# A change to a kernel

A Trainium2 kernel in Tile. Each change is traced through the code before it is run; then its result is given, and at the end why.

## The inputs

From the reference program:

~~~python
D_MODEL = 2048
BATCH = 1
SEQ = 256
DEPTH = 1
HEAD_DIM = 128
A_HEADS = 4
A_QK_DIM = 64
A_V_DIM = 2 * A_QK_DIM
B_HEADS = 4
C_HEADS = 6
C_PATTERNS = ((128, 1), (512, 4), (2048, 16))
BLOCK = 128
D_FF = 4 * D_MODEL
N_BRANCH = 3
EPS = 1e-6
NEG_INF = -1e30
A_QK_W = A_HEADS * 2 * A_QK_DIM
A_WIDTH = A_HEADS * A_V_DIM
B_WIDTH = B_HEADS * HEAD_DIM
C_WIDTH = C_HEADS * HEAD_DIM
PROJ_SPLITS = (A_QK_W, A_QK_W, A_WIDTH,
               B_WIDTH, B_WIDTH, B_WIDTH, B_HEADS,
               C_WIDTH, C_WIDTH, C_WIDTH,
               N_BRANCH * D_MODEL)
IN_COLS = sum(PROJ_SPLITS)
kernel_name = "hybrid_diff_fox_dilated_gated_block"
_drawn_inputs = setup_inputs
def setup_inputs(seed: int = 0) -> dict:
    key = jax.random.key(seed)
    ks = jax.random.split(key, 24)
    def nrm(k, shape, scale):
        return jax.random.normal(k, shape, jnp.float32) * scale
    def gain(k, shape):
        return 1.0 + 0.02 * jax.random.normal(k, shape, jnp.float32)
    return {
        "x": nrm(ks[0], (BATCH, SEQ, D_MODEL), 1.0),
        "g_mix_norm": gain(ks[1], (DEPTH, D_MODEL)),
        "w_in": nrm(ks[2], (DEPTH, D_MODEL, IN_COLS), D_MODEL ** -0.5),
        "b_forget": 2.0 + 0.1 * jax.random.normal(ks[3], (DEPTH, B_HEADS), jnp.float32),
        "b_gate": nrm(ks[4], (DEPTH, N_BRANCH * D_MODEL), 0.02),
        "g_q_a": gain(ks[5], (DEPTH, A_QK_DIM)),
        "g_k_a": gain(ks[6], (DEPTH, A_QK_DIM)),
        "lam_q1": nrm(ks[7], (DEPTH, A_QK_DIM), 0.1),
        "lam_k1": nrm(ks[8], (DEPTH, A_QK_DIM), 0.1),
        "lam_q2": nrm(ks[9], (DEPTH, A_QK_DIM), 0.1),
        "lam_k2": nrm(ks[10], (DEPTH, A_QK_DIM), 0.1),
        "g_sub_a": gain(ks[11], (DEPTH, A_V_DIM)),
        "g_q_b": gain(ks[12], (DEPTH, HEAD_DIM)),
        "g_k_b": gain(ks[13], (DEPTH, HEAD_DIM)),
        "g_q_c": gain(ks[14], (DEPTH, HEAD_DIM)),
        "g_k_c": gain(ks[15], (DEPTH, HEAD_DIM)),
        "w_up_a": nrm(ks[16], (DEPTH, A_WIDTH, D_MODEL), A_WIDTH ** -0.5),
        "w_up_b": nrm(ks[17], (DEPTH, B_WIDTH, D_MODEL), B_WIDTH ** -0.5),
        "w_up_c": nrm(ks[18], (DEPTH, C_WIDTH, D_MODEL), C_WIDTH ** -0.5),
        "w_out": nrm(ks[19], (DEPTH, D_MODEL, D_MODEL), D_MODEL ** -0.5),
        "g_ffn_norm": gain(ks[20], (DEPTH, D_MODEL)),
        "w_ff_in": nrm(ks[21], (DEPTH, D_MODEL, D_FF), D_MODEL ** -0.5),
        "w_ff_out": nrm(ks[22], (DEPTH, D_FF, D_MODEL), D_FF ** -0.5),
    }
def setup_inputs(seed=0):
    import zlib
    import numpy as np
    out = dict(_drawn_inputs(seed))
    spreads = {}
    factors = {'g_mix_norm': 3.327,
     'b_forget': 3.795,
     'b_gate': 8.0,
     'g_q_a': 6.769,
     'g_k_a': 6.814,
     'lam_k1': 30.632,
     'lam_q2': 21.847,
     'lam_k2': 32.165,
     'g_sub_a': 19.815,
     'g_q_b': 8.0,
     'g_k_b': 8.0,
     'g_q_c': 8.0,
     'g_k_c': 8.0,
     'g_ffn_norm': 3.374,
     'lam_q1': 8.0}
    for name, (base, spread) in spreads.items():
        noise = np.random.default_rng([zlib.crc32(name.encode()), seed]).standard_normal(out[name].shape)
        drawn = base * np.exp(spread * noise) if base else spread * noise
        out[name] = __import__('jax').numpy.asarray(drawn.astype(out[name].dtype))
    for name, factor in factors.items():
        out[name] = (out[name] * factor).astype(out[name].dtype)
    return out
~~~

## The kernel

This version passes the check below. Parts that the changes do not touch are left out, as marked.

~~~python
import math
from collections import deque
from contextlib import ExitStack
import numpy as np
import concourse.bass as bass
import concourse.tile as tile
from concourse import mybir
from concourse._compat import with_exitstack
F32 = mybir.dt.float32
F32R = mybir.dt.float32r
AF = mybir.ActivationFunctionType
ALU = mybir.AluOpType
AX = mybir.AxisListType
PSUM = bass.MemoryType.PSUM
P = 128
S = 256
DM = 2048
KT = DM // P
DFF = 4 * DM
AH, BH, CH = 4, 4, 6
EPS = 1e-6
NEG = -1e30
LAM_INIT = 0.8 - 0.6 * math.exp(0.0)
# ... lines 24 to 26 left out
PROJ_STRIPS = [
# ... lines 28 to 32 left out
GATE_STRIPS = [[(G0 + b * DM + c * 512, 512)] for c in range(4) for b in range(3)]
COL_STRIPS = [[(c * 512, 512)] for c in range(4)]
GA = 2
SH = 3
K1, K2 = [0, 1, 4], [2, 3, 5]
SUBS = [(0, 2), (2, 1)]
NREST = KT // GA - SH
def _order(*parts):
    return [(p, i) if p != "n" else "n" for p in parts for i in range(len(SUBS) if p != "n" else 1)]
UNIT = _order("B11", "T2", "n", "n", "T3", "n", "T1", "n", "B21", "n", "T4", "n", "B22", "n", "n", "n", "n")
UNIT_LATE = _order("n", "n", "n", "n", "n", "B11", "T2", "T3", "n", "T1", "n", "B21", "n", "T4", "B22", "n", "n")
UNIT_NORMAL = [(kg, c) for kg in range(SH, KT // GA) for c in range(2)]
V_MIX, V_FFN = 0, 16
V_QA, V_KA, V_SUB, V_QB, V_KB, V_QC, V_KC = range(32, 39)
NVEC = 39
def _strip_width(strip):
    return sum(n for _, n in strip)
def _blocked(mat, strips, g):
    k = mat.shape[0]
    out = []
    for strip in strips:
        sub = np.concatenate([mat[:, c:c + n] for c, n in strip], axis=1) if len(strip) > 1 else \
            mat[:, strip[0][0]:strip[0][0] + strip[0][1]]
        n = sub.shape[1]
        out.append(np.ascontiguousarray(sub.reshape(k // (P * g), g, P, n).transpose(0, 2, 1, 3)).reshape(-1))
    return np.concatenate(out)
def _units(mat, orders):
    w = mat.reshape(KT, P, -1, 2, 512)
    out = []
    for u, order in enumerate(orders):
        block = lambda kts, c: out.append(np.ascontiguousarray(w[kts, :, u, c].transpose(1, 0, 2)).reshape(-1))
        rest = iter(UNIT_NORMAL)
        for k in order:
            if k == "n":
                kg, c = next(rest)
                block([GA * kg + g for g in range(GA)], c)
            elif k == ("B11", 0):
                for kts, c in ((K1, 0), (K2, 1), (K1, 1), (K2, 0)):
                    block(kts, c)
    return np.concatenate(out)
@with_exitstack
def tile_block(ctx: ExitStack, tc: tile.TileContext, io):
    nc = tc.nc
    const = ctx.enter_context(tc.tile_pool(name="const", bufs=1))
    wp = ctx.enter_context(tc.tile_pool(name="wp", bufs=4))
    ps_acc = ctx.enter_context(tc.tile_pool(name="ps_acc", bufs=4, space=PSUM))
    ps_tp = ctx.enter_context(tc.tile_pool(name="ps_tp", bufs=2, space=PSUM))
    ps_sc = ctx.enter_context(tc.tile_pool(name="ps_sc", bufs=2, space=PSUM))
    ident = const.tile([P, P], F32, name="ident")
    tri = const.tile([P, 2 * P], F32, name="tri")
    vecs = const.tile([P, NVEC], F32, name="vecs")
    maskb = const.tile([P, 2 * P], F32, name="maskb")
    bf = const.tile([P, BH], F32, name="bf")
    lamv = const.tile([P, 4, 64], F32, name="lamv")
    expo = const.tile([P, 8], F32, name="expo")
    stat = const.tile([P, 2, 4], F32, name="stat")
    rstd = const.tile([P, 2], F32, name="rstd")
    lam = const.tile([P, 1], F32, name="lam")
    gsub = const.tile([P, 1], F32, name="gsub")
    stat2 = const.tile([P, 2, 4], F32, name="stat2")
    nc.scalar.dma_start(vecs, io["vecs"])
    nc.gpsimd.memset(expo, -0.5)
    nc.scalar.copy(stat2.rearrange("p a b -> p (a b)"), expo)
    def vcol(i):
        return vecs[:, i:i + 1]
    posts, attn = deque(), deque()
    def step(queue):
        try:
            next(queue[0][1])
        except StopIteration:
            queue.popleft()
    def pump():
        for queue in (posts, attn):
            if queue:
                step(queue)
    def drain(queue, label):
        while any(l == label for l, _ in queue):
            step(queue)
    plan = deque()
    for strip in PROJ_STRIPS:
        plan.extend([("w_proj", GA, _strip_width(strip))] * (KT // GA))
    plan.extend([("w_gate", GA, 512)] * (4 * KT // GA))
    for c in range(4):
        for name, nk in (("w_up_a", AH), ("w_up_b", BH), ("w_up_c", CH)):
            plan.extend([(name, GA, 512)] * (nk // GA))
        plan.extend([("w_gate", GA, 512)] * (min(3, 8 - 3 * c) * KT // GA))
    plan.extend([("w_out", GA, 512)] * (4 * KT // GA))
    def plan_units(name, orders=(UNIT, UNIT)):
        for order in orders:
            plan.extend((name, GA, 512) if k == "n" else (name, k) for k in order)
    for q in range(4):
        if q == 0:
            plan.extend([("w_ff_in", GA, 512)] * (4 * KT // GA))
            plan_units("w_ff_out", (UNIT_LATE, UNIT))
        else:
            plan_units("w_ff_in")
            plan_units("w_ff_out")
    offs = {}
    last_load = [None]
    pool = [None]
    ahead = deque()
    def wload(name, g, n, pieces=1, between=None):
        off = offs.get(name, 0)
        size = P * g * n
        offs[name] = off + size
        src = io[name][off:off + size].rearrange("(p g n) -> p g n", p=P, g=g)
        raw = wp.tile([P, g, n], F32, tag="raw", name="raw")
        hi = wp.tile([P, g, n], F32R, tag="whi", name="whi")
        lo = wp.tile([P, g, n], F32R, tag="wlo", name="wlo")
        for i in range(pieces):
            gs = slice(i * g // pieces, (i + 1) * g // pieces)
            if between and i:
                between()
            last_load[0] = nc.sync.dma_start(raw[:, gs, :], src[:, gs, :]).ins
        for i in range(pieces):
            gs = slice(i * g // pieces, (i + 1) * g // pieces)
            nc.scalar.copy(hi[:, gs, :], raw[:, gs, :])
            nc.vector.tensor_tensor(lo[:, gs, :], raw[:, gs, :], hi[:, gs, :].bitcast(F32), op=ALU.subtract)
        return hi, lo
    blocks = {}
    def uload(name, which):
        def block():
            off = offs.get(name, 0)
            size = P * SH * 512
            offs[name] = off + size
            raw = pool[0].tile([P, SH, 512], F32, tag="sraw", name="sraw")
            last_load[0] = nc.sync.dma_start(
                raw, io[name][off:off + size].rearrange("(p g n) -> p g n", p=P, g=SH)).ins
            return raw
        b = blocks
        if which == ("B11", 0):
            b.update({k: block() for k in ("B11", "B22", "B12", "B21")})
        elif which == ("T2", 0):
            b["T3"] = b.pop("B12")
            nc.vector.tensor_tensor(b["T3"], b["B22"], b["T3"], op=ALU.subtract)
            b["T2"] = pool[0].tile([P, SH, 512], F32, tag="sraw", name="sraw")
            nc.vector.tensor_tensor(b["T2"], b["B11"], b["T3"], op=ALU.add)
        elif which == ("T1", 0):
            b["T1"] = b.pop("B11")
            nc.vector.tensor_tensor(b["T1"], b["B22"], b["T2"], op=ALU.subtract)
        elif which == ("T4", 0):
            b["T4"] = b.pop("T2")
            nc.vector.tensor_tensor(b["T4"], b["B21"], b["T4"], op=ALU.subtract)
        g0, n = SUBS[which[1]]
        hi = wp.tile([P, n, 512], F32R, tag="whi", name="whi")
        lo = wp.tile([P, n, 512], F32R, tag="wlo", name="wlo")
        split_into(hi, lo, b[which[0]][:, g0:g0 + n])
        return hi, lo
    def load(dst, src):
        with tc.issue_after(last_load[0]):
            nc.sync.dma_start(dst, src)
    def wahead(depth=2, **how):
        while plan and len(ahead) <= depth:
            what = plan.popleft()
            ahead.append((what, wload(*what, **how) if len(what) == 3 else uload(*what)))
    def wnext(*what):
        wahead()
        got, tiles = ahead.popleft()
        assert got == what, (got, what)
        return tiles
    def strip_rows(name, n, nkt, xh, xl, before=None):
        acc = [ps_acc.tile([P, 512], F32, tag="acc", name="acc") for _ in range(2)]
        for kg in range(0, nkt, GA):
            if before:
                before(kg // GA)
            hi, lo = wnext(name, GA, n)
            for t in range(2):
                for xs, ws, first, last in ((xh, hi, True, False), (xl, hi, False, False), (xh, lo, False, True)):
                    for g in range(GA):
                        kt = kg + g
                        nc.tensor.matmul(
                            acc[t][:, :n], lhsT=xs(kt, t), rhs=ws[:, g, :],
                            start=(first and kt == 0), stop=(last and kt == nkt - 1),
                        )
            pump()
        return acc
    def split_into(hi, lo, src, scale=None):
        if scale is None:
            nc.scalar.copy(hi, src)
            nc.vector.tensor_tensor(lo, src, hi.bitcast(F32), op=ALU.subtract)
        else:
            nc.scalar.activation(hi, src, AF.Copy, scale=scale)
            nc.vector.scalar_tensor_tensor(lo, src, scale, hi.bitcast(F32), op0=ALU.mult, op1=ALU.subtract)
    def unit(name, sums, xh, xl, early, late, order=UNIT):
        bank, r = {}, {}
        home = {"B21": (0, 0), "T4": (0, 1), "B22": (1, 0)}
        tiles = deque(UNIT_NORMAL)
        def passes(acc, x, ws, n, first, last):
            for i, (hl, w) in enumerate(((0, ws[0]), (1, ws[0]), (0, ws[1]))):
                for g in range(n):
                    nc.tensor.matmul(acc, lhsT=x(hl, g), rhs=w[:, g, :],
                                     start=(first and i == 0 and g == 0), stop=(last and i == 2 and g == n - 1))
        def rest(c, t):
            fresh = (c, t) not in r
            if fresh:
                r[c, t] = ps_acc.tile([P, 512], F32, tag="acc", name="acc")
            return r[c, t], fresh
        for what in order:
            if what == "n":
                ws = wnext(name, GA, 512)
                kg, c = tiles.popleft()
                for t in range(2):
                    acc, fresh = rest(c, t)
                    passes(acc, lambda hl, g: (xh, xl)[hl](kg * GA + g, t), ws, GA, fresh, kg == KT // GA - 1)
                if kg == KT // GA - 1:
                    for t in range(2):
                        late(c, t, r[c, t])
            else:
                ws = wnext(name, what)
                k, (g0, n) = what[0], SUBS[what[1]]
                if k in home:
                    acc, fresh = rest(*home[k])
                else:
                    fresh = k not in bank
                    if fresh:
                        pool_, tag = (ps_sc, "sc") if len(bank) < 2 else (ps_tp, "tp")
                        bank[k] = pool_.tile([P, 512], F32, tag=tag, name="pp")
                    acc = bank[k]
                end = what[1] == len(SUBS) - 1
                passes(acc, lambda hl, g: sums[k](hl, g0 + g), ws, n, fresh, end and k not in home)
                if k == "T1" and end:
                    early(bank["B11"], bank["T2"], bank["T3"], bank["T1"])
            pump()
    mid = ExitStack()
    act = mid.enter_context(tc.tile_pool(name="act", bufs=1))
    xT = act.tile([P, KT, 2, S], F32R, name="xT")
    oT = act.tile([P, AH + BH + CH, 2, S], F32R, name="oT")
    att = ExitStack()
    ap = att.enter_context(tc.tile_pool(name="att", bufs=2))
    def xload(j, step=2):
        xt = ap.tile([P, 2, S], F32, tag="qk", name="xt", bufs=5)
        for i in range(0, 2, step):
            nc.sync.dma_start(xt[:, i:i + step, :], io["xT"][:, 2 * j + i:2 * j + i + step, :])
            for kt in range(2 * j + i, 2 * j + i + step):
                split_into(xT[:, kt, 0, :], xT[:, kt, 1, :], xt[:, kt - 2 * j, :], vcol(V_MIX + kt))
            if step == 1 and i == 0:
                yield
    def x_stats(i):
        c, t = i // 2, i % 2
        xr = ap.tile([P, 512], F32, tag="z", name="xr", bufs=4)
        load(xr, io["x"][t * P:(t + 1) * P, c * 512:(c + 1) * 512])
        sq = ap.tile([P, 512], F32, tag="sq", name="sq", bufs=1)
        nc.scalar.activation(sq, xr, AF.Square, accum_out=stat[:, t, c:c + 1])
        if i == 7:
            ss = ap.tile([P, 8], F32, tag="ss", name="ss", bufs=4)
            nc.vector.tensor_reduce(ss[:, 0:2], stat, axis=AX.X, op=ALU.add)
            nc.gpsimd.tensor_scalar(ss[:, 0:2], ss[:, 0:2], 1.0 / DM, EPS, op0=ALU.mult, op1=ALU.add)
            nc.gpsimd.tensor_tensor(rstd, ss[:, 0:2], expo[:, 0:2], op=ALU.pow)
    def small_things():
        load(ident, io["consts"][:, 0:P])
        load(tri, io["consts"][:, P:3 * P])
        load(maskb, io["consts"][:, 3 * P:5 * P])
        load(bf, io["b_forget"].to_broadcast([P, BH]))
        load(lamv.rearrange("p a b -> p (a b)"), io["lam"].to_broadcast([P, 256]))
        nc.vector.tensor_scalar(gsub, vcol(V_SUB), 1.0 - LAM_INIT, None, op0=ALU.mult)
        lp = ap.tile([P, 2, 64], F32, tag="lp", name="lp", bufs=1)
        nc.vector.tensor_tensor(lp, lamv[:, 0:2, :], lamv[:, 2:4, :], op=ALU.mult)
        ls = ap.tile([P, 8], F32, tag="ss", name="ls", bufs=4)
        nc.vector.tensor_reduce(ls[:, 0:2], lp, axis=AX.X, op=ALU.add)
        nc.scalar.activation(ls[:, 2:4], ls[:, 0:2], AF.Exp)
        nc.vector.tensor_tensor(lam, ls[:, 2:3], ls[:, 3:4], op=ALU.subtract)
        nc.vector.tensor_scalar(lam, lam, LAM_INIT, None, op0=ALU.add)
    def rows_of(tl):
        return (lambda kt, t: tl[:, kt, 0, t * P:(t + 1) * P]), (lambda kt, t: tl[:, kt, 1, t * P:(t + 1) * P])
    xh, xl = rows_of(xT)
    def pow_rsqrt(dst, src, nh, d):
        nc.gpsimd.tensor_scalar(src, src, 1.0 / d, EPS, op0=ALU.mult, op1=ALU.add)
        nc.gpsimd.tensor_tensor(dst, src, expo[:, :nh], op=ALU.pow)
    def qk_post(zs, d, parts, dst):
        nh = 512 // d
        rns = {}
        def stats(t):
            sq = ap.tile([P, 512], F32, tag="sq", name="sq", bufs=1)
            nc.vector.tensor_tensor(sq, zs[t], zs[t], op=ALU.mult)
            ss = ap.tile([P, 8], F32, tag="ss", name="ss", bufs=4)
            nc.vector.tensor_reduce(ss[:, :nh], sq.rearrange("p (h d) -> p h d", d=d), axis=AX.X, op=ALU.add)
            rns[t] = ap.tile([P, 8], F32, tag="rn", name="rn", bufs=4)
            pow_rsqrt(rns[t][:, :nh], ss[:, :nh], nh, d)
        def norm(t):
            zh = zs[t].rearrange("p (h d) -> p h d", d=d)
            nc.vector.tensor_tensor(zh, zh, rns[t][:, :nh, None].to_broadcast([P, nh, d]), op=ALU.mult)
        def turn(t):
            tp = ps_tp.tile([P, 4, P], F32, tag="tp", name="tp")
            for i in range(4):
                nc.tensor.transpose(tp[:, i, :], zs[t][:, i * P:(i + 1) * P], ident)
            for lo_, hi_, col in parts:
                nc.scalar.activation(dst[:, lo_:hi_, t * P:(t + 1) * P], tp[:, lo_:hi_, :], AF.Copy, scale=vcol(col))
# ... lines 320 to 329 left out
    def evac_rows(acc, n, tag="z", bufs=4):
        zs = []
        for t in range(2):
            z = ap.tile([P, 512], F32, tag=tag, name="zs", bufs=bufs)
            nc.scalar.activation(z[:, :n], acc[t][:, :n], AF.Copy, scale=rstd[:, t:t + 1])
            zs.append(z)
        return zs
    def qk_strip(d, parts, label):
        acc = strip_rows("w_proj", 512, KT, xh, xl)
        drain(posts, label)
        zs = evac_rows(acc, 512)
        dst = ap.tile([P, 4, S], F32, tag="qk", name="qk", bufs=5)
        posts.append((label, qk_post(zs, d, parts, dst)))
        return dst
    def v_strip(n):
        acc = strip_rows("w_proj", n, KT, xh, xl)
        v = ap.tile([P, 2, 512], F32, tag="v", name="v", bufs=3)
        nv = min(n, 512) if n != 260 else 256
        for t in range(2):
            nc.scalar.activation(v[:, t, :nv], acc[t][:, :nv], AF.Copy, scale=rstd[:, t:t + 1])
        return v, acc
    def softmax_unit(scs, bias, scale, nks):
        outs = []
        mx = ap.tile([P, 4], F32, tag="mx", name="mx", bufs=4)
        sm = ap.tile([P, 4], F32, tag="sm", name="sm", bufs=4)
        rc = ap.tile([P, 4], F32, tag="rc", name="rc", bufs=4)
        for j, (sc, b, nk) in enumerate(zip(scs, bias, nks)):
            s = ap.tile([P, 2, S], F32, tag="s", name="s", bufs=4)
# ... lines 358 to 370 left out
    def attend_a(q, k, v):
        tab = ap.tile([P, 6, S], F32, tag="tab", name="tab", bufs=2)
        load(tab[:, 0:AH, :].rearrange("p a b -> p (a b)"),
                            io["consts"][:, 5 * P:5 * P + AH * S])
        osb = [ap.tile([P, AH, P], F32, tag="o", name="o", bufs=2) for _ in range(2)]
        yield
        for hp in range(2):
            for b in range(2):
                nk = P * (b + 1)
                scs = [ps_sc.tile([P, 2, S], F32, tag="sc", name="sc") for _ in range(2)]
# ... lines 381 to 393 left out
                tp = ps_tp.tile([P, 2, 2, P], F32, tag="tp", name="tp")
# ... lines 395 to 397 left out
                pT = ap.tile([P, 2, 2, P], F32, tag="pT", name="pT", bufs=3)
                nc.scalar.copy(pT[:, :, :b + 1, :], tp[:, :, :b + 1, :])
                yield
                po = ps_sc.tile([P, 2, P], F32, tag="sc", name="po")
# ... lines 402 to 408 left out
        for b in range(2):
            sq = ap.tile([P, 512], F32, tag="sq", name="sq", bufs=1)
            of = osb[b].rearrange("p h d -> p (h d)")
            nc.vector.tensor_tensor(sq, of, of, op=ALU.mult)
            ss = ap.tile([P, 8], F32, tag="ss", name="ss", bufs=4)
            nc.vector.tensor_reduce(ss[:, :AH], sq.rearrange("p (h d) -> p h d", d=P), axis=AX.X, op=ALU.add)
            rn = ap.tile([P, 8], F32, tag="rn", name="rn", bufs=4)
# ... lines 416 to 419 left out
            tp = ps_tp.tile([P, AH, P], F32, tag="tp", name="tp")
# ... lines 421 to 425 left out
    def attend_bc(qa, ka, va, bias, heads, base):
        for u in range(heads // 2):
            hs = (2 * u, 2 * u + 1)
            s0 = ps_sc.tile([P, 2, S], F32, tag="sc", name="sc")
            s1 = ps_sc.tile([P, 2, S], F32, tag="sc", name="sc")
# ... lines 431 to 440 left out
            for i in range(2):
                tp = ps_tp.tile([P, 4, P], F32, tag="tp", name="tp")
# ... lines 443 to 445 left out
                pT = ap.tile([P, 4, P], F32, tag="pT", name="pT", bufs=3)
# ... lines 447 to 449 left out
            po = ps_sc.tile([P, 2, S], F32, tag="sc", name="po")
# ... lines 451 to 456 left out
    def attend_c(q0, qk1, k2, v0, v1):
        tab = ap.tile([P, 6, S], F32, tag="tab", name="tab", bufs=2)
        c0 = 5 * P + AH * S
        load(tab.rearrange("p a b -> p (a b)"), io["consts"][:, c0:c0 + CH * S])
        yield
        yield from attend_bc(
            lambda h: q0[:, h, :] if h < 4 else qk1[:, h - 4, :],
            lambda h: qk1[:, 2 + h, :] if h < 2 else k2[:, h - 2, :],
            lambda h, t: (v0 if h < 4 else v1)[:, t, (h % 4) * P:(h % 4 + 1) * P],
            lambda h: (tab[:, h:h + 2, P:], tab[:, h:h + 2, :]),
            CH, AH + BH,
        )
    nf = const.tile([P, 2, BH], F32, name="nf")
    nq = const.tile([P, 2, BH], F32, name="nq")
    ss2 = const.tile([P, 2], F32, name="ss2")
    const.tile([P, 104], F32, name="fill")
    def forget(zf):
        w = [ap.tile([P, 2, BH], F32, tag=f"fw{i}", name="fw", bufs=1) for i in range(5)]
# ... lines 475 to 491 left out
        pn = ps_sc.tile([P, 2, BH], F32, tag="sc", name="pn")
# ... lines 493 to 498 left out
    def attend_b(q, k, v):
        t1 = ap.tile([P, 6, S], F32, tag="tab", name="tab", bufs=2)
        t0 = ap.tile([P, BH, P], F32, tag="tab0", name="tab0", bufs=1)
        for hp in range(2):
            nfb = ap.tile([P, 2, 2, P], F32, tag="sq", name="nfb", bufs=1)
            nc.vector.tensor_copy(nfb, nf[:, :, 2 * hp:2 * hp + 2, None].to_broadcast([P, 2, 2, P]))
            yield
            pn = ps_sc.tile([P, 2, S], F32, tag="sc", name="pn")
# ... lines 507 to 520 left out
    first = xload(0, step=1)
    wahead(depth=0, pieces=2, between=lambda: next(first))
    for _ in first:
        pass
    for j in (1, 2):
        for _ in xload(j):
# ... lines 527 to 531 left out
    q0 = ap.tile([P, 4, S], F32, tag="qk", name="qk", bufs=5)
    posts.append(("c", qk_post(evac_rows(acc0, 512), P, [(0, 4, V_QC)], q0)))
    qk1 = ap.tile([P, 4, S], F32, tag="qk", name="qk", bufs=5)
    posts.append(("c", qk_post(evac_rows(acc1, 512), P, [(0, 2, V_QC), (2, 4, V_KC)], qk1)))
    k2 = qk_strip(P, [(0, 4, V_KC)], "c")
    v0, _ = v_strip(512)
    v1, acc = v_strip(260)
    zf = ap.tile([P, 2, BH], F32, tag="zf", name="zf", bufs=1)
# ... lines 540 to 546 left out
    vb, _ = v_strip(512)
# ... lines 548 to 551 left out
    va, _ = v_strip(512)
# ... lines 553 to 555 left out
    def gate_strips(n):
        for _ in range(n):
            c, b = todo.popleft()
            bias = act.tile([P, 512], F32, tag="bg", name="bgt", bufs=2)
            col = b * DM + c * 512
            load(bias, io["b_gate"][:, col:col + 512].to_broadcast([P, 512]))
            acc = strip_rows("w_gate", 512, KT, xh, xl)
            for t in range(2):
                g = act.tile([P, 512], F32, tag="gate", name="gate", bufs=8)
                nc.vector.scalar_tensor_tensor(g, acc[t], rstd[:, t:t + 1], bias, op0=ALU.mult, op1=ALU.add)
                gates[c, b, t] = g
# ... lines 567 to 571 left out
    right = out_side.enter_context(tc.tile_pool(name="right", bufs=1, side="right"))
    mT = right.tile([P, KT, 2, S], F32R, name="mT")
    right.tile([P, 120], F32, name="fill_r")
    up = ExitStack()
    upp = up.enter_context(tc.tile_pool(name="upp", bufs=2))
    up_parts = (("w_up_a", AH, 0), ("w_up_b", BH, AH), ("w_up_c", CH, AH + BH))
    def up_chunk(c):
        m = [upp.tile([P, 512], F32, tag="m", name="m", bufs=4) for _ in range(2)]
# ... lines 580 to 590 left out
        for t in range(2):
            tp = ps_tp.tile([P, 4, P], F32, tag="tp", name="tp")
            for i in range(4):
                nc.tensor.transpose(tp[:, i, :], m[t][:, i * P:(i + 1) * P], ident)
            cs = slice(t * P, (t + 1) * P)
            split_into(mT[:, 4 * c:4 * c + 4, 0, cs], mT[:, 4 * c:4 * c + 4, 1, cs], tp)
    for c in range(4):
        up_chunk(c)
        gate_strips(min(3, len(todo)))
    up.close()
    mid.close()
    ff = ctx.enter_context(tc.tile_pool(name="ff", bufs=1))
    x1 = ff.tile([P, 2, DM], F32, name="x1")
    x1T = ff.tile([P, KT, 2, S], F32R, name="x1T")
    load(x1, io["x"].rearrange("(t p) d -> p t d", p=P))
    mh, ml = rows_of(mT)
    for c in range(4):
        acc = strip_rows("w_out", 512, KT, mh, ml)
        cs = slice(c * 512, (c + 1) * 512)
        for t in range(2):
            nc.vector.tensor_tensor(x1[:, t, cs], acc[t], x1[:, t, cs], op=ALU.add)
            sq = ff.tile([P, 512], F32, tag="y", name="sq2", bufs=4)
            nc.scalar.activation(sq, x1[:, t, cs], AF.Square, accum_out=stat2[:, t, c:c + 1])
        for j in range(2):
            tp = ps_tp.tile([P, 2, S], F32, tag="tp", name="tp")
            for i in range(2):
                kt = 4 * c + 2 * j + i
                for t in range(2):
                    nc.tensor.transpose(tp[:, i, t * P:(t + 1) * P], x1[:, t, kt * P:(kt + 1) * P], ident)
            for i in range(2):
                kt = 4 * c + 2 * j + i
                split_into(x1T[:, kt, 0, :], x1T[:, kt, 1, :], tp[:, i, :], vcol(V_FFN + kt))
    nc.vector.tensor_reduce(ss2, stat2, axis=AX.X, op=ALU.add)
    nc.gpsimd.tensor_scalar(ss2, ss2, 1.0 / DM, EPS, op0=ALU.mult, op1=ALU.add)
    nc.gpsimd.tensor_tensor(ss2, ss2, expo[:, 0:2], op=ALU.pow)
    out_side.close()
    wfill = ctx.enter_context(tc.tile_pool(name="wfill", bufs=1, side="right"))
    wfill.tile([P, 120], F32, name="fill_w")
    wff = ctx.enter_context(tc.tile_pool(name="wff", bufs=6, side="right"))
    pool[0] = wff
    x1h, x1l = rows_of(x1T)
    S_USE = {"T1": 0, "T2": 1, "T3": 2, "B22": 3}
    def sums_of(a, ss):
        (a11, a12), (a21, a22) = a
        n = ss.shape[3]
        sf = ff.tile([P, 4, n, P], F32, tag="sf", name="sf", bufs=1)
        a21s = ff.tile([P, n, P], F32, tag="a21", name="a21s", bufs=1)
        nc.scalar.copy(a21s, a21)
        nc.vector.tensor_tensor(sf[:, 0], a22, a21s, op=ALU.add)
        nc.vector.tensor_tensor(sf[:, 2], a11, a21s, op=ALU.subtract)
        nc.vector.scalar_tensor_tensor(sf[:, 1], a11, -1.0, sf[:, 0], op0=ALU.mult, op1=ALU.add)
        nc.vector.tensor_tensor(sf[:, 3], a12, sf[:, 1], op=ALU.subtract)
        split_into(ss[:, 0], ss[:, 1], sf)
    def sums_for(at, ss):
        sums = {k: (lambda hl, g, i=i: ss[:, hl, i, g, :]) for k, i in S_USE.items()}
        sums["B11"] = lambda hl, g: at(K1[g], hl, slice(0, P))
        sums["B21"] = lambda hl, g: at(K2[g], hl, slice(0, P))
        sums["T4"] = lambda hl, g: at(K2[g], hl, slice(P, S))
        return sums
    def partial_sums(p1, p6, p7, p5):
        p1s = ff.tile([P, 512], F32, tag="p1", name="p1s", bufs=1)
        uu = ff.tile([P, 2, 512], F32, tag="uu", name="uu", bufs=1)
        wz = ff.tile([P, 2, 512], F32, tag="wz", name="wz", bufs=1)
        nc.scalar.copy(p1s, p1)
        nc.vector.tensor_tensor(uu[:, 0, :], p6, p1s, op=ALU.add)
        nc.vector.tensor_tensor(uu[:, 1, :], p7, uu[:, 0, :], op=ALU.add)
        nc.vector.tensor_tensor(wz, p5[:, None, :].to_broadcast([P, 2, 512]), uu, op=ALU.add)
        return p1s, uu[:, 1, :], wz
    def hidden_rows(ys, hh, ss, wait):
        for _ in range(wait):
            yield
        tps = []
        for t in range(2):
            yield
            tp = ps_tp.tile([P, 4, P], F32, tag="tp", name="tp")
            for i in range(4):
                nc.tensor.transpose(tp[:, i, :], ys[t][:, i * P:(i + 1) * P], ident)
            ts = slice(t * P, (t + 1) * P)
            split_into(hh[:, :, 0, ts], hh[:, :, 1, ts], tp)
            tps.append(tp)
        if ss is not None:
            yield
            g0, n = SUBS[ss[1]]
            sums_of([[tp[:, n * i:n * i + n, :] for i in range(2)] for tp in tps], ss[0][:, :, :, g0:g0 + n, :])
    rrow = ff.tile([P, S], F32, name="rrow")
    sx = ff.tile([P, 2, 4, SH, P], F32R, name="sx")
    scaled = []
    def scale_rows():
        tp = ps_sc.tile([P, S], F32, tag="sc", name="rr")
        for t in range(2):
            dg = ff.tile([P, P], F32, tag="a21", name="dg", bufs=1)
# ... lines 682 to 684 left out
        for g in range(0, KT, 4):
            yield
            f = wff.tile([P, 4, S], F32, tag="sraw", name="xs")
# ... lines 688 to 690 left out
            nc.vector.tensor_tensor(f, f, rrow[:, None, :].to_broadcast([P, 4, S]), op=ALU.mult)
            scaled.append(f)
    def split_rows():
        yield
        for g, f in enumerate(scaled):
            yield
            split_into(x1T[:, 4 * g:4 * g + 4, 0, :], x1T[:, 4 * g:4 * g + 4, 1, :], f)
            if g < len(SUBS):
                yield
                g0, n = SUBS[g]
                sums_of([[f[:, n * j:n * j + n, i * P:(i + 1) * P] for j in range(2)] for i in range(2)],
                        sx[:, :, :, g0:g0 + n, :])
    for q in range(4):
        hid = [ff.tile([P, 4, 2, S], F32R, tag="hid", name="hid", bufs=4) for _ in range(4)]
        ss = ff.tile([P, 2, 4, SH, P], F32R, tag="ss", name="ss", bufs=1)
        for sidx in range(4 if q == 0 else 0):
            if sidx == 1:
                attn.append(("x", scale_rows()))
            acc = strip_rows("w_ff_in", 512, KT, x1h, x1l)
            ys = []
            for t in range(2):
                y = ff.tile([P, 512], F32, tag="y", name="y", bufs=4)
                nc.scalar.activation(y, acc[t], AF.Relu, scale=ss2[:, t:t + 1])
                nc.scalar.activation(y, y, AF.Square)
                ys.append(y)
            posts.append(("h", hidden_rows(ys, hid[sidx], (ss, sidx) if sidx < len(SUBS) else None, 1)))
        for u in range(2 if q else 0):
            more = {}
            def early(*p):
                more[0, 0], more[0, 1], wz = partial_sums(*p)
                more[1, 0], more[1, 1] = wz[:, 0, :], wz[:, 1, :]
            def late(c, t, acc):
                y = ff.tile([P, 512], F32, tag="y", name="y", bufs=4)
                nc.vector.tensor_tensor(y, acc, more[c, t], op=ALU.add)
                nc.scalar.activation(y, y, AF.Relu)
                nc.scalar.activation(y, y, AF.Square)
                more["y", t] = y
                if t:
                    i = 2 * u + c
                    posts.append(("h", hidden_rows([more["y", 0], y], hid[i], (ss, i) if i < len(SUBS) else None,
                                                   0 if c else 2)))
            unit("w_ff_in", sums_for(lambda kt, hl, ts: x1T[:, kt, hl, ts], sx), x1h, x1l, early, late)
        if q == 0:
            drain(attn, "x")
            attn.append(("x", split_rows()))
        hidh = lambda kt, t: hid[kt // 4][:, kt % 4, 0, t * P:(t + 1) * P]
        hidl = lambda kt, t: hid[kt // 4][:, kt % 4, 1, t * P:(t + 1) * P]
        for u in range(2):
            cols = [slice(1024 * u + 512 * c, 1024 * u + 512 * (c + 1)) for c in range(2)]
            def early(*p):
                p1s, u3, wz = partial_sums(*p)
                nc.vector.tensor_tensor(x1[:, 0, cols[0]], p1s, x1[:, 0, cols[0]], op=ALU.add)
                nc.vector.tensor_tensor(x1[:, 1, cols[0]], u3, x1[:, 1, cols[0]], op=ALU.add)
                nc.vector.tensor_tensor(x1[:, :, cols[1]], wz, x1[:, :, cols[1]], op=ALU.add)
            def late(c, t, acc):
                nc.vector.tensor_tensor(x1[:, t, cols[c]], acc, x1[:, t, cols[c]], op=ALU.add)
                if q == 3:
                    load(io["out"][t * P:(t + 1) * P, cols[c]], x1[:, t, cols[c]])
            unit("w_ff_out", sums_for(lambda kt, hl, ts: hid[kt // 4][:, kt % 4, hl, ts], ss), hidh, hidl, early, late,
                 UNIT_LATE if (q, u) == (0, 0) else UNIT)
        drain(attn, "x")
def _consts():
    f = np.float32
    i = np.arange(P)[:, None]
    dist = (P + i - np.arange(2 * P)[None, :])
    causal = np.where(dist >= 0, f(0), f(NEG)).astype(f)
    cols = [np.eye(P, dtype=f)]
    cols.append((np.arange(P)[:, None] <= np.arange(P)[None, :]).astype(f))
    cols.append(np.ones((P, P), f))
    cols.append(causal)
    def slopes(n):
        return [f(2.0) ** (f(-8.0) * f(h) / f(n)) for h in range(1, n + 1)]
    for sl in slopes(AH):
        cols.append(np.where(dist >= 0, -sl * dist.astype(f), f(NEG)).astype(f))
    count = ((dist >= 0) & (dist <= 128)).astype(int) + ((dist >= 0) & (dist % 4 == 0)) + \
        ((dist >= 0) & (dist % 16 == 0))
    logs = np.where(count > 0, np.log(np.maximum(count, 1)), 0.0)
    for sl in slopes(CH):
        cols.append(np.where(count > 0, (-sl * dist.astype(f)).astype(np.float64) + logs, NEG).astype(f))
    return np.ascontiguousarray(np.concatenate(cols, axis=1))
def kernel(**inputs):
    import concourse.bacc as _bacc
    from concourse.bass_utils import run_bass_kernel_spmd as _run
    a = {k: np.asarray(v) for k, v in inputs.items()}
    x = a["x"][0]
    w_in = a["w_in"][0]
    rows = lambda v: v[0].reshape(KT, P).T
    two = lambda v: np.concatenate([v[0], v[0]])[:, None]
    one = lambda v: v[0][:, None]
    arrays = {
        "x": np.ascontiguousarray(x),
        "xT": np.ascontiguousarray(x.T.reshape(KT, P, S).transpose(1, 0, 2)),
        "vecs": np.ascontiguousarray(np.concatenate(
            [rows(a["g_mix_norm"]), rows(a["g_ffn_norm"]), two(a["g_q_a"]), two(a["g_k_a"]), one(a["g_sub_a"]),
             one(a["g_q_b"]), one(a["g_k_b"]), one(a["g_q_c"]), one(a["g_k_c"])], axis=1)),
        "lam": np.concatenate([a["lam_q1"], a["lam_q2"], a["lam_k1"], a["lam_k2"]], axis=1),
        "b_forget": np.ascontiguousarray(a["b_forget"]),
        "b_gate": np.ascontiguousarray(a["b_gate"]),
        "consts": _consts(),
        "w_proj": _blocked(w_in, PROJ_STRIPS, GA),
        "w_gate": _blocked(w_in, GATE_STRIPS, GA),
        "w_up_a": _blocked(a["w_up_a"][0], COL_STRIPS, GA),
        "w_up_b": _blocked(a["w_up_b"][0], COL_STRIPS, GA),
        "w_up_c": _blocked(a["w_up_c"][0], COL_STRIPS, GA),
        "w_out": _blocked(a["w_out"][0], COL_STRIPS, GA),
        "w_ff_in": np.concatenate(
            [_blocked(a["w_ff_in"][0][:, :DM], COL_STRIPS, GA), _units(a["w_ff_in"][0][:, DM:], [UNIT] * 6)]),
        "w_ff_out": np.concatenate([_units(a["w_ff_out"][0][q * DM:(q + 1) * DM], [UNIT if q else UNIT_LATE, UNIT]) for q in range(4)]),
    }
    nc = _bacc.Bacc("TRN2", target_bir_lowering=False, num_devices=1, dynamic_dma_scratch_size=4096)
    io = {}
    for name, v in arrays.items():
        io[name] = nc.dram_tensor(f"in_{name}_dram", v.shape, mybir.dt.from_np(v.dtype), kind="ExternalInput").ap()
    io["out"] = nc.dram_tensor("out_0_dram", (S, DM), F32, kind="ExternalOutput").ap()
    with tile.TileContext(nc, schedule_with_timeline_sim=True) as tc:
        tile_block(tc, io)
    r = _run(nc, [{f"in_{k}_dram": v for k, v in arrays.items()}], core_ids=[0])
    return r.results[0]["out_0_dram"].reshape(1, S, DM)
~~~

## The check

Each version is built for the chip and then run in the instruction-level simulator with its race detector on. The run must end, and the outputs must be finite and agree with the reference within bounds. A version can fail by a data race, a semaphore race, a deadlock, NaN or inf, wrong values, a read of memory that it has not written, or a refusal by the build. The simulator fills memory that was never written with NaN and refuses most reads of bytes that still belong to an earlier tile. Tile gives a tile its slot at its first write; tiles of one tag take their slots in the order in which the code first writes them, while other ready work may be reordered; a deadlock over slots is found when the kernel is built. The race detector takes semaphore waits and drains, with what follows from them, as order. Queue order serves between TensorE's matmuls and transposes, except in the row-tile case below; on another engine it does not order a compute instruction's write after an earlier compute instruction's read, whatever the distance. It also counts as data races, when nothing orders them, two engines on one PSUM bank and 32-partition quadrant, reads included; two matmuls from different row tiles of one tiling mode into one bank and quadrant; and two Pool instructions in which different Q7 cores both read or both write the same 16 partitions, the cores being counted from each operand's start partition. A wait on an engine's compute instruction covers its earlier compute instructions. Most reads of SBUF or PSUM bytes last written under another tensor's name are refused, padding included.

## Change 1, to the kernel above

~~~diff
--- before.py
+++ after.py
@@ -39,8 +39,9 @@
 NREST = KT // GA - SH
 def _order(*parts):
     return [(p, i) if p != "n" else "n" for p in parts for i in range(len(SUBS) if p != "n" else 1)]
-UNIT = _order("B11", "T2", "n", "n", "T3", "n", "T1", "n", "B21", "n", "T4", "n", "B22", "n", "n", "n", "n")
-UNIT_LATE = _order("n", "n", "n", "n", "n", "B11", "T2", "T3", "n", "T1", "n", "B21", "n", "T4", "B22", "n", "n")
+UNIT = _order("B11", "n", "n", "n", "T2", "n", "T3", "n", "T1", "n", "B21", "n", "B22", "n", "T4", "n", "n")
+UNIT_LATE = _order("n", "n", "n", "n", "n", "B11", "T2", "T3", "n", "T1", "n", "B21", "n", "B22", "T4", "n", "n")
+BLOCKS = {"B12": (0, 1), "B11": (0, 0), "B21": (1, 0), "B22": (1, 1)}
 UNIT_NORMAL = [(kg, c) for kg in range(SH, KT // GA) for c in range(2)]
 V_MIX, V_FFN = 0, 16
 V_QA, V_KA, V_SUB, V_QB, V_KB, V_QC, V_KC = range(32, 39)
@@ -56,20 +57,12 @@
         n = sub.shape[1]
         out.append(np.ascontiguousarray(sub.reshape(k // (P * g), g, P, n).transpose(0, 2, 1, 3)).reshape(-1))
     return np.concatenate(out)
-def _units(mat, orders):
-    w = mat.reshape(KT, P, -1, 2, 512)
-    out = []
-    for u, order in enumerate(orders):
-        block = lambda kts, c: out.append(np.ascontiguousarray(w[kts, :, u, c].transpose(1, 0, 2)).reshape(-1))
-        rest = iter(UNIT_NORMAL)
-        for k in order:
-            if k == "n":
-                kg, c = next(rest)
-                block([GA * kg + g for g in range(GA)], c)
-            elif k == ("B11", 0):
-                for kts, c in ((K1, 0), (K2, 1), (K1, 1), (K2, 0)):
-                    block(kts, c)
-    return np.concatenate(out)
+def _unit_rest(mat):
+    w = mat.reshape(KT // GA, GA, P, -1, 2, 512).transpose(3, 0, 4, 2, 1, 5)
+    return np.concatenate([u[kg, c].reshape(-1) for u in w for kg, c in UNIT_NORMAL])
+def _unit_blocks(mat):
+    w = mat.reshape(KT, P, -1, 2, 512).transpose(2, 3, 1, 0, 4)
+    return np.concatenate([u[c][:, (K1, K2)[h]].reshape(-1) for u in w for h, c in BLOCKS.values()])
 @with_exitstack
 def tile_block(ctx: ExitStack, tc: tile.TileContext, io):
     nc = tc.nc
@@ -117,13 +110,18 @@
             plan.extend([(name, GA, 512)] * (nk // GA))
         plan.extend([("w_gate", GA, 512)] * (min(3, 8 - 3 * c) * KT // GA))
     plan.extend([("w_out", GA, 512)] * (4 * KT // GA))
+    units = []
     def plan_units(name, orders=(UNIT, UNIT)):
         for order in orders:
+            units.append((name + "_blocks", sum(n == name + "_blocks" for n, _ in units)))
             plan.extend((name, GA, 512) if k == "n" else (name, k) for k in order)
     for q in range(4):
         if q == 0:
             plan.extend([("w_ff_in", GA, 512)] * (4 * KT // GA))
+            plan.append(("first", 2))
+            at = len(plan)
             plan_units("w_ff_out", (UNIT_LATE, UNIT))
+            plan.insert(at + 3, ("first", 4))
         else:
             plan_units("w_ff_in")
             plan_units("w_ff_out")
@@ -149,34 +147,46 @@
             nc.scalar.copy(hi[:, gs, :], raw[:, gs, :])
             nc.vector.tensor_tensor(lo[:, gs, :], raw[:, gs, :], hi[:, gs, :].bitcast(F32), op=ALU.subtract)
         return hi, lo
-    blocks = {}
+    blocks, ready, done = {}, {}, [0]
+    def fetch(u, n):
+        if u == len(units):
+            return
+        name, at = units[u]
+        size = P * SH * 512
+        got = ready.setdefault(u, {})
+        for i, k in enumerate(list(BLOCKS)[len(got):n], len(got)):
+            off = (at * len(BLOCKS) + i) * size
+            got[k] = pool[0].tile([P, SH, 512], F32, tag="sraw", name="sraw")
+            last_load[0] = nc.sync.dma_start(
+                got[k], io[name][off:off + size].rearrange("(p g n) -> p g n", p=P, g=SH)).ins
     def uload(name, which):
-        def block():
-            off = offs.get(name, 0)
-            size = P * SH * 512
-            offs[name] = off + size
-            raw = pool[0].tile([P, SH, 512], F32, tag="sraw", name="sraw")
-            last_load[0] = nc.sync.dma_start(
-                raw, io[name][off:off + size].rearrange("(p g n) -> p g n", p=P, g=SH)).ins
-            return raw
-        b = blocks
+        b, u = blocks, done[0]
+        k, last = which[0], which[1] == len(SUBS) - 1
         if which == ("B11", 0):
-            b.update({k: block() for k in ("B11", "B22", "B12", "B21")})
+            fetch(u, len(BLOCKS))
+            b.update(ready.pop(u))
         elif which == ("T2", 0):
             b["T3"] = b.pop("B12")
             nc.vector.tensor_tensor(b["T3"], b["B22"], b["T3"], op=ALU.subtract)
             b["T2"] = pool[0].tile([P, SH, 512], F32, tag="sraw", name="sraw")
             nc.vector.tensor_tensor(b["T2"], b["B11"], b["T3"], op=ALU.add)
+            fetch(u + 1, 1)
         elif which == ("T1", 0):
             b["T1"] = b.pop("B11")
             nc.vector.tensor_tensor(b["T1"], b["B22"], b["T2"], op=ALU.subtract)
-        elif which == ("T4", 0):
-            b["T4"] = b.pop("T2")
-            nc.vector.tensor_tensor(b["T4"], b["B21"], b["T4"], op=ALU.subtract)
         g0, n = SUBS[which[1]]
         hi = wp.tile([P, n, 512], F32R, tag="whi", name="whi")
         lo = wp.tile([P, n, 512], F32R, tag="wlo", name="wlo")
-        split_into(hi, lo, b[which[0]][:, g0:g0 + n])
+        split_into(hi, lo, b[k][:, g0:g0 + n])
+        if last:
+            if k == "B21":
+                b["T4"] = b.pop("T2")
+                nc.vector.tensor_tensor(b["T4"], b["B21"], b["T4"], op=ALU.subtract)
+            if k in ("T3", "T1", "B21"):
+                fetch(u + 1, {"T3": 2, "T1": 3, "B21": 4}[k])
+            if k == "T4":
+                done[0] += 1
+                b.clear()
         return hi, lo
     def load(dst, src):
         with tc.issue_after(last_load[0]):
@@ -184,6 +194,9 @@
     def wahead(depth=2, **how):
         while plan and len(ahead) <= depth:
             what = plan.popleft()
+            if what[0] == "first":
+                fetch(0, what[1])
+                continue
             ahead.append((what, wload(*what, **how) if len(what) == 3 else uload(*what)))
     def wnext(*what):
         wahead()
@@ -700,6 +713,8 @@
                 g0, n = SUBS[g]
                 sums_of([[f[:, n * j:n * j + n, i * P:(i + 1) * P] for j in range(2)] for i in range(2)],
                         sx[:, :, :, g0:g0 + n, :])
+    ET = mybir.EngineType
+    ctx.enter_context(tc.manual_schedule(engines={ET.PE, ET.DVE, ET.Activation, ET.SP}))
     for q in range(4):
         hid = [ff.tile([P, 4, 2, S], F32R, tag="hid", name="hid", bufs=4) for _ in range(4)]
         ss = ff.tile([P, 2, 4, SH, P], F32R, tag="ss", name="ss", bufs=1)
@@ -794,8 +809,11 @@
         "w_up_c": _blocked(a["w_up_c"][0], COL_STRIPS, GA),
         "w_out": _blocked(a["w_out"][0], COL_STRIPS, GA),
         "w_ff_in": np.concatenate(
-            [_blocked(a["w_ff_in"][0][:, :DM], COL_STRIPS, GA), _units(a["w_ff_in"][0][:, DM:], [UNIT] * 6)]),
-        "w_ff_out": np.concatenate([_units(a["w_ff_out"][0][q * DM:(q + 1) * DM], [UNIT if q else UNIT_LATE, UNIT]) for q in range(4)]),
+            [_blocked(a["w_ff_in"][0][:, :DM], COL_STRIPS, GA), _unit_rest(a["w_ff_in"][0][:, DM:])]),
+        "w_ff_in_blocks": _unit_blocks(a["w_ff_in"][0][:, DM:]),
+        "w_ff_out": np.concatenate([_unit_rest(a["w_ff_out"][0][q * DM:(q + 1) * DM]) for q in range(4)]),
+        "w_ff_out_blocks": np.concatenate(
+            [_unit_blocks(a["w_ff_out"][0][q * DM:(q + 1) * DM]) for q in range(4)]),
     }
     nc = _bacc.Bacc("TRN2", target_bir_lowering=False, num_devices=1, dynamic_dma_scratch_size=4096)
     io = {}
~~~

### Trace

1. The diff, hunk by hunk.
 - `UNIT`, `UNIT_LATE`: new item orders, with B22 before T4. `BLOCKS` names four blocks as (row half, column).
 - `_units` is replaced by `_unit_rest` and `_unit_blocks`: DRAM layouts.
 - `plan_units` fills `units`. Plan items `("first", 2)` and `("first", 4)` are added.
 - `fetch` and `uload`: tag `sraw` of `wff` (bufs=6), SP DMAs, DVE sums in place but for T2.
 - `wahead`: runs `fetch` for "first" items.
 - `tc.manual_schedule` over PE, DVE, Activation and SP, from the q loop on.
 - Arrays `w_ff_in_blocks`, `w_ff_out_blocks`.

2. Orders. Are there still ten "n" per unit? `UNIT`: 3 + 1 + 1 + 1 + 1 + 1 + 2 = 10. `UNIT_LATE`: 5 + 1 + 1 + 1 + 2 = 10. `UNIT_NORMAL` has kg 3..7 by 2 columns, 10. The last two are (7,0) and (7,1), so `late` follows all products, T4 included. In `UNIT`, the n items before B21, B22 and T4 have already opened banks (0,0), (0,1) and (1,0), and `fresh` comes from `r`, so `start` is set once per bank.

3. Layouts. `_unit_rest` transposes to (u, kg, c, P, GA, 512) and emits `u[kg, c]`, matching a `(p g n)` view. `_unit_blocks` has (u, c, P, KT, 512). `u[c][:, (K1, K2)[h]]` is [128, 3, 512], again `(p g n)`. B12 is K1, column 1; B21 is K2, column 0: the former pieces. `fetch` takes `off = (at * 4 + i) * size`, with `at` counting units of that name: 0..7 for `w_ff_out_blocks`, 0..5 for `w_ff_in_blocks`. Each array has just that many units, so the last offset is inside it.

4. Sums. T3 = B22 - B12, T2 = B11 + T3, T1 = B22 - T2, T4 = B21 - T2. T4 now overwrites T2 after B21's last split; T1 has read T2 by then, and T2's own splits precede. B22 is not overwritten before its splits. The algebra agrees with the removed code.

5. Steady state of `sraw`, with six slots. Unit u holds B12, B11, B21, B22; T2 makes 5; `fetch(u + 1, 1)` makes 6. After T3's last split its tile is dead, and `fetch(u + 1, 2)` takes that slot. After T1, `fetch` 3 takes the next. After B21's split and the T4 sum, `fetch` 4 takes B21's. Every request comes after the code of the release it needs, so order kept as written suffices here. At the following T2, old B22 and T4 are dead too: 4 + 1 + 1 = 6.

6. Start-up of `sraw`: does the same hold for unit 0? In q = 0, `scale_rows` makes `f = wff.tile([P, 4, S], F32, tag="sraw", name="xs")` for `g in range(0, KT, 4)`: four tiles, kept in `scaled`. They are read later by `split_rows`, which is appended only after the four w_ff_in strips.
 `wnext` fills `ahead` to three and pops one. There are 32 w_ff_in items, numbers 0..31. At `wnext` of number 30, `ahead` is [30, 31]; `("first", 2)` is popped and takes two `sraw` tiles. The count is 4 + 2 = 6: full, with nothing blocked.

7. When is `("first", 4)` popped? `plan.insert(at + 3, ...)` puts it after n0, n1, n2 of `UNIT_LATE`. Item 30's call also loads n0; item 31's loads n1; `wnext` of n0 loads n2. At `wnext` of n1, `ahead` is [n1, n2], length 2, so the loop pops `("first", 4)` and then n3. Hence `fetch(0, 4)` asks for the tiles of B21 and B22, the seventh and eighth `sraw` tiles, before n3's load.

8. What has `split_rows` done by then? It is the only entry of `attn`, since `drain(attn, "x")` precedes it, and each `pump` advances it once.
 Pump after n0: first `yield`, no work. After n1: the yield inside g = 0. After n2: `split_into` of f0, then the yield. After n3: `sums_of` on f0, its last reader. f1 ends after the sixth pump, f2 and f3 after the seventh and eighth.
 So at `wnext` of n1 one pump has run, no xs tile has been split, and all six slots belong to f0..f3, B12 and B11. B12 and B11 are first read at the B11 and T2 items, later still.

9. Does the code's order then close a cycle? SP in code order: DMA into B21, DMA into B22, then n3's `nc.sync.dma_start(raw...)`. The first needs a slot, the earliest of which is released by f0's last reader.
 Activation in code order: n3's `nc.scalar.copy(hi...)`, issued inside `wnext` of n1, precedes `split_into` of f0 (pump after n2) and the `nc.scalar.copy(a21s, a21)` of `sums_of` (pump after n3). n3's copy needs n3's `raw`, which stands behind B21's DMA on SP.
 So B21's DMA waits for f0's release; f0's release waits for Activation work behind n3's copy; n3's copy waits for n3's DMA; that DMA is behind B21's on SP. DVE has the same shape with n3's `lo`.

10. Might reordering break that cycle? Without the manual block, the scheduler could send n3's load ahead of B21's, or split f0 ahead of n3's copy; the former version leaned on this freedom. Here `tc.manual_schedule(engines={ET.PE, ET.DVE, ET.Activation, ET.SP})` covers both queues of the cycle and is entered before `for q in range(4)`. By its name and argument that call keeps the written order on those engines. The skill's page on PSUM gives Activation and Vector queues as strict FIFO, so once an order is fixed, n3's copy cannot be overtaken on the chip either.

11. Could a seventh slot exist? `wff` has `bufs=6` and `sraw` is its only printed tag. The bodies left out in `scale_rows` (lines 682 to 684 and 688 to 690) cannot end the life of an f that `split_rows` reads later. No earlier release is printed.

12. Remaining places. PSUM `tp` holds T3 and T1 plus `hidden_rows` transposes; `UNIT` places four n items and T2 before T3, giving pending posts several pumps first, though part of the queue's use is unseen. Operands of the moved DVE sums stay in SBUF in F32 with equal shapes, so they are legal.

13. Weighing. Layouts, offsets, flags and steady-state slots hold. The start-up request for B21 is made three pumps before the code of f0's last reader, with n3's load and split between them on the ordered engines. That closes a ring over slots, which the build would find before any value is computed. The remaining doubt is how strictly the manual block holds the order. The forecast is a deadlock.

Verdict before the run: it deadlocks (chance of passing: 23 in 100).

### Result

The version deadlocked.

~~~text
DeadlockException: Deadlock detected!
Tile sraw_6433 (needed by I-6434, InstDMACopy from kernel.py::160) is waiting for a slot of tag 'sraw' (without tag= or offset=, a tile's tag is its name) of pool 'wff' (bufs=6); all of that tag's slots are held by sraw_6367, sraw_6369, xs_5919, xs_5972, xs_6020, xs_6059.
If the tiles on a line above must be live at the same time, raise bufs= for their tag or give some of them another tag.
  line 823, in kernel: with tile.TileContext(nc, schedule_with_timeline_sim=True) as tc:
~~~

## Trying a fix

Step 9 found it: `sraw_6433` is B21's tile, needed by DMA I-6434; `sraw_6367` and `sraw_6369` are B12 and B11, and `xs_5919` to `xs_6059` are f0 to f3. The four `xs` tiles must be read out before unit 0 requests more slots.

~~~diff
--- before.py
+++ after.py
@@ -748,5 +748,6 @@
         if q == 0:
             drain(attn, "x")
-            attn.append(("x", split_rows()))
+            for _ in split_rows():
+                pass
         hidh = lambda kt, t: hid[kt // 4][:, kt % 4, 0, t * P:(t + 1) * P]
         hidl = lambda kt, t: hid[kt // 4][:, kt % 4, 1, t * P:(t + 1) * P]
~~~

All readers of f0 to f3 now precede `wnext` of n0. B21 and B22 take two freed slots, and T2 and unit 1's B12 take the other two, so T2's early request, which would fall before the pumps freeing f2 and f3, is covered as well. The scratch tiles `sf` and `a21` are still reused in order, and `x1T` is rewritten after the last strip. Counts fit; PSUM order in later units remains the main doubt. Chance of passing: 85 in 100.

The patched version passed the check.

The run confirms that reading out all four `xs` tiles before unit 0 cures the deadlock reported at B21's request, and that T2's request then closes none; no run tested the two apart, and the patched version was not run on a chip. The prefetch and `manual_schedule` stay. Given up is the interleaving of `split_rows` with the pumps of unit 0. The PSUM doubt of the forecast did not come true.

## Why change 1 failed

A slot request closes no ring if the last reader of the tile that it displaces stands earlier in the ordered queues. B21's request stood ahead of f0's last reader instead, with n3's load and copy between them. This ring rests on `bufs=6`, the message and the code's order; no run prints the queue part. The first kernel also loaded unit 0's blocks before `split_rows` had finished, but it had no `manual_schedule`, so other ready work could be reordered.

On a chip. The build stops while the instructions are being ordered, so no program exists and nothing reaches a chip.

The trace in hindsight. Steps 7 to 9 decided it and hold: the pop inside `wnext` of n1, one pump run by then, and the ring through n3's load and copy.

Step 10 took the effect of `manual_schedule` from its name and argument. The deadlock fits that reading, but no run without the call is shown for this version. Step 11 stood beside unseen lines of `scale_rows`; the message settles that all four xs tiles were still held.

The trace stopped at B21's request. T2's own, made after five pumps of unit 0, also came before the pumps that free f2 and f3. Step 12's doubt over `tp` led to no failure in the patched version, which passed.

To carry over. When a change prefetches into a tag whose slots other tiles still hold, and fixes the issue order with `manual_schedule`, count the live slots at each request, the later ones included. Where the last reader of a slot's holder comes later in code order than the request, check that neither it nor work ahead of it in its queue waits for the request or for work queued behind the request.
